# A change to a kernel

A Trainium2 kernel in Tile. Each change is traced through the code before it is run; then its result is given, and at the end why.

## The inputs

From the reference program:

~~~python
D_MODEL = 1024
BATCH = 1
SEQ = 512
DEPTH = 2
N_MIXERS = 2
D_FF = 2816
HG_HEADS = 8
HG_KEY = D_MODEL // HG_HEADS
HG_VAL = D_MODEL // HG_HEADS
HG_CHUNK = 64
FOX_HEADS = 16
FOX_HEAD_DIM = D_MODEL // FOX_HEADS
Q_BLOCK = 128
N_HG_LAYERS = (DEPTH + 1) // 2
N_FOX_LAYERS = DEPTH // 2
EPS = 1e-6
MASK_VALUE = -1e30
MIN_GATE = 1e-30
kernel_name = "hgrn2_fox_macaron_interleaved"
_drawn_inputs = setup_inputs
def setup_inputs(seed: int = 0) -> dict:
    key = jax.random.key(seed)
    ks = jax.random.split(key, 16)
    f32 = jnp.float32
    D = D_MODEL
    def w(k, shape, fan_in):
        return jax.random.normal(k, shape, f32) * (fan_in ** -0.5)
    return {
        "x": jax.random.normal(ks[0], (BATCH, SEQ, D), f32),
        "norm_g": 1.0 + 0.05 * jax.random.normal(ks[1], (DEPTH, 3, D), f32),
        "ffn_w_in": w(ks[2], (DEPTH, 2, D, 2 * D_FF), D),
        "ffn_w_out": w(ks[3], (DEPTH, 2, D_FF, D), D_FF),
        "hg_w_in": w(ks[4], (N_HG_LAYERS, D, 4 * D), D),
        "hg_lb_logits": 0.5 * jax.random.normal(ks[5], (N_HG_LAYERS, HG_HEADS * HG_KEY), f32),
        "hg_out_norm_g": 1.0 + 0.05 * jax.random.normal(ks[6], (N_HG_LAYERS, HG_VAL), f32),
        "hg_w_out": w(ks[7], (N_HG_LAYERS, D, D), D),
        "fox_w_in": w(ks[8], (N_FOX_LAYERS, D, 4 * D + FOX_HEADS), D),
        "fox_b_f": 2.0 + 0.5 * jax.random.normal(ks[9], (N_FOX_LAYERS, FOX_HEADS), f32),
        "fox_q_norm_g": 1.0 + 0.05 * jax.random.normal(ks[10], (N_FOX_LAYERS, FOX_HEAD_DIM), f32),
        "fox_k_norm_g": 1.0 + 0.05 * jax.random.normal(ks[11], (N_FOX_LAYERS, FOX_HEAD_DIM), f32),
        "fox_w_out": w(ks[12], (N_FOX_LAYERS, D, D), D),
    }
def setup_inputs(seed=0):
    import zlib
    import numpy as np
    out = dict(_drawn_inputs(seed))
    spreads = {}
    factors = {'fox_q_norm_g': 7.744, 'fox_k_norm_g': 8.0}
    for name, (base, spread) in spreads.items():
        noise = np.random.default_rng([zlib.crc32(name.encode()), seed]).standard_normal(out[name].shape)
        drawn = base * np.exp(spread * noise) if base else spread * noise
        out[name] = __import__('jax').numpy.asarray(drawn.astype(out[name].dtype))
    for name, factor in factors.items():
        out[name] = (out[name] * factor).astype(out[name].dtype)
    return out
~~~

## The kernel

This version passes the check below. Parts that the changes do not touch are left out, as marked.

~~~python
import math
from contextlib import ExitStack
import numpy as np
import concourse.bass as bass
import concourse.tile as tile
from concourse import mybir
from concourse._compat import with_exitstack
F32 = mybir.dt.float32
F32R = mybir.dt.float32r
AF = mybir.ActivationFunctionType
ALU = mybir.AluOpType
AX = mybir.AxisListType
PSUM = bass.MemoryType.PSUM
P = 128
D = 1024
T = 512
H = T // 2
DFF = 2816
NK = D // P
NF = DFF // P
NT = T // P
HG_H = 8
FH = 16
FD = 64
# ... lines 25 to 27 left out
LEVELS = (1, 2, 4, 8, 16)
@with_exitstack
def trunk(ctx: ExitStack, tc: tile.TileContext, a):
    nc = tc.nc
    MM = nc.tensor.matmul
    const = ctx.enter_context(tc.tile_pool(name="const", bufs=1))
# ... lines 34 to 42 stand in the diff
            slot = turn_of[tag]
            turn_of[tag] += 1
        n = math.prod(shape)
        whole = BYTES.get(tag, 4096) // 4
        t = sb.tile([P, whole], dt, tag=f"{tag}{slot % BUFS[tag]}", name=name, bufs=1)[:, :n]
        if len(shape) == 1:
            return t
        names = "abcd"[:len(shape)]
# ... lines 51 to 62 stand in the diff
    ident = const.tile([P, P], F32, name="ident")
    nc.scalar.dma_start(ident, a["ident"])
    gn = at("y", [P], "gn")
    nc.scalar.dma_start(gn[:6 * NK], a["norm_g"].rearrange("l i (k p) -> (l i k) p", p=P))
    X = sb.tile([P, NT, D], F32, tag="X", name="X")
    for c in range(NT):
        nc.sync.dma_start(X[:, c, :], a["x"][0, c * P:(c + 1) * P, :])
# ... lines 70 to 80 left out
    wz = const.tile([P, NK, FH], F32, name="wz")
    def late_constants():
        nc.scalar.dma_start(cmask, a["cmask"])
        nc.scalar.dma_start(hgain, a["hg_out_norm_g"].rearrange("o p -> p o"))
        for half in range(2):
            hs = slice(half * FD, (half + 1) * FD)
# ... lines 87 to 90 left out
        nc.scalar.dma_start(bf, a["fox_b_f"].rearrange("o p -> p o"))
        nc.scalar.dma_start(lbl, a["hg_lb_logits"][0].rearrange("(h p) -> p h", p=P))
        nc.vector.tensor_sub(lbt, lbl, lbl)
        nc.scalar.activation(lbt, lbt, AF.Exp)
        nc.vector.reciprocal(lbl, lbt)
# ... lines 96 to 108 stand in the diff
        MM(out, lhsT=ll, rhs=rh, start=False, stop=last, skip_group_check=more)
    def rsqrt_cols(dst, src, n, inv, name):
        v = small(n, name + "v")
        nc.vector.tensor_scalar(v, src, inv, EPS, op0=ALU.mult, op1=ALU.add)
        nc.gpsimd.tensor_tensor(dst, v, nhalf[:, :n], op=ALU.pow)
    class Norm:
        def __init__(self, l, i, blocks):
            self.id, self.blocks = f"n{l}{i}", blocks
            self.g = gains[:, (l * 3 + i) * NK:(l * 3 + i + 1) * NK]
            self.B, self.h, self.l, self.gx = {}, [], [], []
        def squares(self, c, half):
            junk = at("y", [T], f"{self.id}sq{c}{half}")
            nc.scalar.activation(junk, X[:, c, half * T:(half + 1) * T], AF.Square, accum_out=ssq[:, c, half:half + 1])
        def root(self, j):
            cs = slice(2 * j, 2 * j + 2)
            nc.vector.tensor_add(var[:, cs], ssq[:, cs, 0], ssq[:, cs, 1])
            rsqrt_cols(rstd[:, cs], var[:, cs], 2, 1.0 / D, f"{self.id}r{j}")
        def scaled(self, j):
            self.ys = []
            for kh in range(2):
                for t in range(2):
                    y = at(("V2", "V3")[kh], [T], f"{self.id}y{j}{kh}{t}")
                    c = 2 * j + t
                    nc.scalar.activation(y, X[:, c, kh * T:(kh + 1) * T], AF.Copy, scale=rstd[:, c:c + 1])
                    self.ys.append(y)
        def turn(self, j, kh):
            if j == 0 and self.blocks:
                self.gx.append(at("ar", [2, 4, H], f"{self.id}g{kh}"))
            elif j == 0 and kh == 0:
                self.slot = turn_of["bh"]
                self.h = [at("bh", [2, T], f"{self.id}h{k}", F32R) for k in range(4)]
                self.l = [at("bl", [2, T], f"{self.id}l{k}", F32R) for k in range(4)]
            for kp in range(2):
                pt = psum(f"{self.id}t{j}{kh}{kp}", (2, H))
                for kk in range(2):
                    for t in range(2):
# ... lines 145 to 178 stand in the diff
        def __init__(self):
            self.early = []
            self.hooks = []
            self.mm = None
            self.post = None
    class Line:
        def __init__(self, steps):
            self.steps, self.done = steps, -1
            self.by = {}
            for n, s in enumerate(steps):
                for lead, what in s.early:
                    self.by.setdefault(max(0, n - lead), []).append(what)
        def ahead(self):
            for what in self.by.pop(0, []):
                what()
        def run(self):
            for n, s in enumerate(self.steps):
                if n and self.steps[n - 1].post:
                    self.steps[n - 1].post()
                for what in s.hooks:
                    what()
                for what in self.by.pop(n, []):
                    what()
                s.mm()
# ... lines 203 to 273 stand in the diff
                    nc.vector.tensor_mul(out, y, out)
# ... lines 275 to 320 stand in the diff
            return src[r0:r0 + n * P, mh * 512:mh * 512 + 512].rearrange("(k p) c -> p k c", p=P)
        def load(kh, mh, q, tag, name):
# ... lines 323 to 366 stand in the diff
                for t in range(2):
# ... lines 368 to 412 stand in the diff
        for p in order:
            for q in range(nq):
                s = Step()
# ... lines 416 to 453 stand in the diff
    def proj_N(norm, src, cs, nm, parts=None):
        parts = parts or [load_N(src, q, cs, nm) for q in range(4)]
        for c in range(NT):
            ts = slice(c * P, (c + 1) * P)
            o = psum(f"{nm}p{c}", kind="mm")
            for k in range(NK):
                h, l = parts[k // 2]
# ... lines 461 to 467 stand in the diff
        h, l = split(w, W_HL, [NK, P], nm)
        o = psum(nm + "p", kind="mm")
        for k in range(NK):
            mm3(o, h[:, k, :], l[:, k, :], norm.cut("h", k), norm.cut("l", k), k == 0, k == NK - 1)
        return o
    def acts():
        tiles = {}
        def get(kh, g):
            if (kh, g) not in tiles:
                tiles[kh, g] = at("ar3" if g == 2 else "ar", [2, 3 if g == 2 else 4, H], f"act{kh}{g}")
            return tiles[kh, g]
        return get
    def head_tile(act, k):
        return act(k // 4, 0)[:, :, k % 4, :]
    def halves(ap):
        return ap.rearrange("p (j t) -> p j t", j=2)
    def hgrn(norm, act, parts):
# ... lines 485 to 491 stand in the diff
            V = at("ar", [NT, 512], f"V{pr}")
            for c, pv in proj_N(norm, w_in, [2 * D + pr * 256], f"hv{pr}", parts if pr == 0 else None):
                nc.scalar.copy(V[:, c, :], pv)
                if pr == 0 and c == 1:
                    norm.turn(1, 0)
                    norm.turn(1, 1)
            Vs.append(V)
        def project(pr, mid=None):
            def temp(i, name):
                tag, slot = spare[pr % 2 * 3 + i]
                return at(tag, [2, T], name, slot=slot)
            q, f, K = temp(0, f"q{pr}"), temp(1, f"f{pr}"), temp(2, f"K{pr}")
            for e in range(2):
                h = pr * 2 + e
                wq = load_T(w_in, h * P, f"hq{h}")
                wf = load_T(w_in, D + h * P, f"hz{h}")
                pq = proj_T(norm, wq, f"hq{h}")
                sg = at("p1", [T], f"sq{h}")
# ... lines 510 to 513 left out
                nc.scalar.activation(K[:, e], pz, AF.Sigmoid, scale=-1.0)
                nc.vector.tensor_scalar(f[:, e], f[:, e], olb[:, h:h + 1], lb[:, h:h + 1], op0=ALU.mult, op1=ALU.add)
                nc.vector.tensor_scalar_max(f[:, e], f[:, e], MIN_GATE)
                nc.vector.tensor_scalar_mul(K[:, e], K[:, e], olb[:, h:h + 1])
                if e == 0 and mid is not None:
                    mid()
            if pr == 2:
# ... lines 521 to 528 stand in the diff
                for c in range(NT):
                    cs = slice(c * P, (c + 1) * P)
                    MM(pd[:, c, :], lhsT=K[:, e, cs], rhs=q[:, e, cs], start=True, stop=True)
# ... lines 532 to 538 stand in the diff
                nb = P // (2 * m)
                pl = psum(f"lv{pr}_{m}", (2 * NT, nb, m), "lv")
                Qv = Q.rearrange("p e (c b two m) -> p (e c) b two m", c=NT, two=2, m=m)
                Kc = K.rearrange("p e (c t) -> p (e c) t", c=NT)
# ... lines 543 to 546 left out
                else:
                    for b in range(nb):
                        rows = slice(2 * b * m, (2 * b + 1) * m)
                        for c in range(2 * NT):
                            MM(pl[rows, c, b, :], lhsT=Kc[:, c, rows], rhs=Qv[:, c, b, 1, :], start=True, stop=True)
                nb_ = 2 * T // (2 * m)
# ... lines 553 to 559 left out
                else:
                    nt = room[:, used:used + nb_]
                    used += nb_
                nc.vector.tensor_mul(nt, tv[:, :, 0], tv[:, :, 1])
                tot = nt
                if m < 32:
                    mk = masks[:, LEVELS.index(m), :].bitcast(mybir.dt.int32).rearrange("p (b m) -> p b m", m=m)
                    nc.vector.copy_predicated(Av[:, :, :, 1, :], mk.unsqueeze(1).to_broadcast([P, 2 * NT, nb, m]), pl)
                else:
                    for b in range(nb):
                        rows = slice(2 * b * m, (2 * b + 1) * m)
                        nc.scalar.copy(Av[rows, :, b, 1, :], pl[rows, :, b, :])
# ... lines 572 to 579 stand in the diff
                for c in range(NT - 1):
                    nc.tensor.transpose(pk[:, c, :], K[:, e, c * P:(c + 1) * P], ident)
                nc.scalar.copy(KT[:, e], pk)
                pS = psum(f"hS{pr}{e}", (NT - 1, P), "lv")
                for c in range(NT - 1):
                    MM(pS[:, c, :], lhsT=KT[:, e, c, :], rhs=V[:, c, hs], start=True, stop=True)
                nc.scalar.copy(S[:, e, 0, :], pS[:, 0, :])
                for c in range(1, NT - 1):
                    nc.vector.scalar_tensor_tensor(S[:, e, c, :], S[:, e, c - 1, :], tot[:, e * NT + c:e * NT + c + 1], pS[:, c, :],
                                                   op0=ALU.mult, op1=ALU.add)
            return S
        def values(pr, e, A, Q, S, V):
            h = pr * 2 + e
            hs = slice(e * P, (e + 1) * P)
            po = psum(f"ho{h}", (NT, P), "po" if e == 0 else "lv")
# ... lines 595 to 614 left out
        def finish(pr, ons, gs):
            for e in range(2):
                h = pr * 2 + e
                pt = psum(f"hot{h}", kind="ms")
# ... lines 619 to 623 left out
        for pr in range(HG_H // 2):
            q, f, K = nxt_in
            V = Vs[pr // 2][:, :, pr % 2 * 256:(pr % 2 + 1) * 256]
            wg = [load_T(w_in, 3 * D + (pr * 2 + e) * P, f"hg{pr * 2 + e}") for e in range(2)]
            A, Q, tot = tree(pr, q, f, K)
            g0 = gate(pr, 0, wg[0])
            S = states(pr, K, V, tot)
# ... lines 631 to 637 left out
    def fox(norm, act, parts):
        w_in = a["fox_w_in"][0]
# ... lines 640 to 644 left out
        def stack(which, i, name, shape, dt=F32R):
            tag, slot = {"QH": ("bh", b0 + i), "QL": ("bl", b0 + i), "KS": (("bh", "bl")[i], b0 + 2)}[which]
            return at(tag, shape, name, dt, slot=slot)
        def forget(pz):
            z = stack("QH", 0, "zf", [T], F32)[:FH]
            e = stack("QL", 0, "ef", [T], F32)[:FH]
            one16 = stack("KS", 0, "one16", [T], F32)[:FH]
# ... lines 652 to 654 left out
            nc.scalar.activation(e, e, AF.Exp, scale=-1.0)
            nc.scalar.activation(e, e, AF.Ln, bias=ones[:FH])
            nc.vector.scalar_tensor_tensor(e, z, 0.0, e, op0=ALU.min, op1=ALU.subtract)
            nc.vector.tensor_tensor_scan(z, one16, e, 0.0, op0=ALU.mult, op1=ALU.add)
            nc.sync.dma_start(cd, z)
        def values(gr):
            V = at("ar3", [NT, 256], f"xV{gr}")
# ... lines 662 to 668 stand in the diff
                    continue
                h, l = (at("ar", [4, n], f"xv{x}{q}", F32R, slot=ar0 + 2 * q + i) for i, x in enumerate("hl"))
                for cs, raw in ((slice(0, 256), w), (slice(256, n), wz[:, 4 * q:4 * q + 4, :])):
                    nc.scalar.activation(h[:, :, cs], raw, AF.Copy)
                    nc.vector.tensor_sub(l[:, :, cs], raw, r32(h[:, :, cs]))
                hs.append((h, l))
            zn = at("y", [NT, FH], "zn") if gr == 0 else None
            for c in range(NT):
                ts = slice(c * P, (c + 1) * P)
                pv = psum(f"xvp{gr}{c}", kind="mm")
                for k in range(NK):
                    h, l = hs[k // 4]
                    mm3(pv[:, :n], norm.cut("h", k, ts), norm.cut("l", k, ts), h[:, k % 4, :], l[:, k % 4, :], k == 0, k == NK - 1)
                nc.scalar.copy(V[:, c, :], pv[:, :256])
# ... lines 683 to 690 left out
        def attend(gr, pr, stacks, V, sgT):
            QH, QL, KS = stacks[pr]
# ... lines 693 to 721 left out
            def rest():
                po = psum(f"xo{gr}{pr}", kind="po")
                for s in range(NT):
                    N = (NT - s) * P
                    for par in range(2):
                        h = gr * 4 + pr * 2 + par
                        pT = psum(f"pT{h}{s}", kind="ms")
# ... lines 729 to 731 left out
                        if par:
                            nc.scalar.copy(PT, pT[:, :N])
                        else:
                            nc.vector.tensor_copy(PT, pT[:, :N])
                    for par in range(2):
                        rows = slice(par * FD, (par + 1) * FD)
                        MM(po[rows, s * P:], lhsT=V[:, s, (pr * 2 + par) * FD:(pr * 2 + par + 1) * FD],
                           rhs=PPs[par][:, s, s:, :].rearrange("p t q -> p (t q)"), start=s == 0, stop=s == NT - 1)
# ... lines 740 to 746 stand in the diff
                    norm.turn(1, 0)
                    norm.turn(1, 1)
                for i in range(2):
                    nc.scalar.copy(nat[i][:, c], pv[:, i * 256:(i + 1) * 256])
                sq = at("V3", [T], f"xs{gr}{c}")
                nc.scalar.activation(sq, pv, AF.Square)
                nc.vector.tensor_reduce(ss[:, c], sq.rearrange("p (h d) -> p h d", d=FD), axis=AX.X, op=ALU.add)
            rr = small(NT * 8, f"xrr{gr}")
            rsqrt_cols(rr, ss.rearrange("p c h -> p (c h)"), NT * 8, 1.0 / FD, f"xr{gr}")
            for i in range(2):
                n4 = nat[i].rearrange("p c (h d) -> p c h d", d=FD)
                r4 = rr.rearrange("p (c h) -> p c h", h=8)[:, :, 4 * i:4 * i + 4]
# ... lines 759 to 765 stand in the diff
            gate(0)
            stacks = []
            for pr in range(2):
                QH, QL, KS = (stack(x, pr, f"{x}{gr}{pr}", [2, T]) for x in ("QH", "QL", "KS"))
                for which, gcol in ((0, qgain), (1, kgain)):
                    pt = psum(f"xtp{which}{gr}{pr}", kind="ms")
                    for c in range(NT):
                        nc.tensor.transpose(pt[:, c * P:(c + 1) * P], nat[which][:, c, pr * P:(pr + 1) * P], ident)
                    for par in range(2):
                        own = slice(par * FD, (par + 1) * FD)
                        oth = slice((1 - par) * FD, (2 - par) * FD)
                        if which == 0:
                            nc.scalar.activation(QH[own, par], pt[own], AF.Copy, scale=gcol[own])
                            nc.scalar.activation(QH[oth, par], pt[own], AF.Copy, scale=gcol[own])
# ... lines 780 to 799 left out
    def feed(norm):
        seen = []
        def done(c, half):
            norm.squares(c, half)
            seen.append(c)
            mine = [x for x in seen if x // 2 == c // 2]
            if len(mine) == 4:
                norm.root(c // 2)
                if c < 2:
                    norm.scaled(0)
        return done
    def store(c, half):
        cs = slice(half * T, (half + 1) * T)
# ... lines 813 to 822 left out
    def macaron(l, i, norm, done):
        act = acts()
        nm = f"f{l}{i}"
        steps = steps_in(nm, a["ffn_w_in"][l, i], norm, act)
        turn_second(norm, steps)
        outs, first = steps_out(nm + "o", a["ffn_w_out"][l, i], NF // 2, act, 0.5, done)
# ... lines 829 to 833 left out
        for half in range(2):
# ... lines 835 to 846 left out
    s, o, first = macaron(0, 0, n0, feed(norms[0, 1]))
# ... lines 848 to 851 left out
    n0.turn(0, 1)
# ... lines 853 to 855 left out
    parts = to_mixer(s, o, first, norms[0, 1], a["hg_w_in"][0], [2 * D], "hv0")
    act = acts()
    late = hgrn(norms[0, 1], act, parts)
    n2, n3, n4 = norms[0, 2], norms[1, 0], norms[1, 1]
    ho, hf = steps_out("ho_", a["hg_w_out"][0], 4, act, 1.0, feed(n2), late=late)
    turn_first(n2, ho, hf["p3"], hf["p3"] + 1)
    s1, o1, f1 = macaron(0, 1, n2, feed(n3))
    turn_first(n3, o1, f1["p5"] + 4, f1["p3"] + 1)
    s2, o2, f2 = macaron(1, 0, n3, feed(n4))
    parts = to_mixer(ho + s1 + o1 + s2, o2, f2, n4, a["fox_w_in"][0], [0, D], "xq0")
# ... lines 866 to 873 stand in the diff
_INS = ["x", "norm_g", "ffn_w_in", "ffn_w_out", "hg_w_in", "hg_lb_logits", "hg_out_norm_g", "hg_w_out",
        "fox_w_in", "fox_b_f", "fox_q_norm_g", "fox_k_norm_g", "fox_w_out"]
def _constants():
    i = np.arange(P)
    s, t = i[:, None], i[None, :]
    masks = np.stack([((s // (2 * m) == t // (2 * m)) & (s // m % 2 == 0))[:, i // m % 2 == 1] for m in LEVELS], axis=1)
    return {
        "ident": np.eye(P, dtype=np.float32),
        "masks": np.ascontiguousarray(masks.astype(np.float32)),
# ... lines 883 to 899 left out
~~~

## The check

Each version is built for the chip and then run in the instruction-level simulator with its race detector on. The run must end, and the outputs must be finite and agree with the reference within bounds. A version can fail by a data race, a semaphore race, a deadlock, NaN or inf, wrong values, a read of memory that it has not written, or a refusal by the build. The simulator fills memory that was never written with NaN and refuses most reads of bytes that still belong to an earlier tile. Tile gives a tile its slot at its first write; tiles of one tag take their slots in the order in which the code first writes them, while other ready work may be reordered; a deadlock over slots is found when the kernel is built.

## Change 1, to the kernel above

~~~diff
--- before.py
+++ after.py
@@ -34,9 +34,9 @@
     sb = ctx.enter_context(tc.tile_pool(name="sb", bufs=1))
     ps = ctx.enter_context(tc.tile_pool(name="ps", bufs=1, space=PSUM))
     dram = ctx.enter_context(tc.tile_pool(name="dram", bufs=1, space=bass.MemoryType.DRAM))
-    BUFS = {"ar": 4, "ar3": 2, "wx": 5, "wxs": 1, "wr": 4, "wh": 4, "wl": 4, "bh": 7, "bl": 7,
-            "p1": 3, "V2": 2, "V3": 2, "y": 2, "s": 8}
-    BYTES = {"ar": 8192, "ar3": 6144, "wxs": 2048, "p1": 2048, "V2": 2048, "V3": 2048, "y": 2048, "s": 128}
+    BUFS = {"ar": 4, "ar3": 2, "wa": 5, "wb": 5, "wh": 4, "wl": 4, "bh": 7, "bl": 7,
+            "p1": 2, "V2": 2, "V3": 2, "y": 2, "s": 8}
+    BYTES = {"ar": 8192, "ar3": 6144, "p1": 2048, "V2": 2048, "V3": 2048, "y": 2048, "s": 128}
     turn_of = dict.fromkeys(BUFS, 0)
     def at(tag, shape, name, dt=F32, slot=None):
         if slot is None:
@@ -51,12 +51,13 @@
         return t.rearrange(f"p ({' '.join(names)}) -> p {' '.join(names)}", **dict(zip(names[1:], shape[1:])))
     def small(n, name):
         return at("s", [32], name)[:, :n]
-    BANKS = {"all": range(8), "mm": (0, 1, 2), "lv": (3, 4), "ms": (5, 6), "po": (7,)}
+    BANKS = {"block": range(6), "turn": (6, 7), "mm": (0, 1, 2), "lv": (3, 4), "ms": (5, 6), "po": (7,)}
     bank_turn = dict.fromkeys(BANKS, 0)
-    def psum(name, shape=(T,), kind="all"):
-        banks = BANKS[kind]
-        bank = banks[bank_turn[kind] % len(banks)]
-        bank_turn[kind] += 1
+    def psum(name, shape=(T,), kind="turn", bank=None):
+        if bank is None:
+            banks = BANKS[kind]
+            bank = banks[bank_turn[kind] % len(banks)]
+            bank_turn[kind] += 1
         return ps.tile([P, *shape], F32, tag=f"b{bank}", name=name, bufs=1)
     def r32(ap):
         return ap.bitcast(F32)
@@ -96,13 +97,19 @@
         nc.vector.tensor_mul(lbt, lbt, lbl)
         nc.vector.tensor_sub(lb, lbt, lbt)
         nc.vector.tensor_scalar(olb, lb, -1.0, 1.0, op0=ALU.mult, op1=ALU.add)
-    def split(raw, hl, shape, name):
+    def split(raw, hl, shape, name, negative=False):
         h = at(hl[0], shape, name + "h", F32R)
         l = at(hl[1], shape, name + "l", F32R)
-        nc.scalar.activation(h, raw, AF.Copy)
-        nc.vector.tensor_sub(l, raw, r32(h))
+        if negative:
+            nc.scalar.activation(h, raw, AF.Copy, scale=-1.0)
+            nc.vector.scalar_tensor_tensor(l, raw, -1.0, r32(h), op0=ALU.mult, op1=ALU.subtract)
+        else:
+            nc.scalar.activation(h, raw, AF.Copy)
+            nc.vector.tensor_sub(l, raw, r32(h))
         return h, l
     W_HL, B_HL = ("wh", "wl"), ("bh", "bl")
+    def add_dma(out, in_):
+        nc.gpsimd.dma_start(out, in_, accum_op=ALU.add)
     def mm3(out, lh, ll, rh, rl, first, last, more=False):
         MM(out, lhsT=lh, rhs=rh, start=first, stop=False, skip_group_check=more)
         MM(out, lhsT=lh, rhs=rl, start=False, stop=False, skip_group_check=more)
@@ -145,34 +152,39 @@
                         k = kp * 2 + kk
                         nc.tensor.transpose(pt[:, kk, t * P:(t + 1) * P], self.ys[kh * 2 + t][:, k * P:(k + 1) * P], ident)
                 k = kh * 4 + kp * 2
-                if self.blocks:
+                if self.blocks and j == 0:
                     nc.vector.tensor_mul(self.gx[kh][:, j, kp * 2:kp * 2 + 2, :], pt,
                                          self.g[:, k:k + 2].unsqueeze(2).to_broadcast([P, 2, H]))
+                    continue
+                if self.blocks:
+                    for kk in range(2):
+                        nc.scalar.activation(self.gx[kh][:, j, kp * 2 + kk, :], pt[:, kk, :], AF.Copy,
+                                             scale=self.g[:, k + kk:k + kk + 1])
                     continue
                 for kk in range(2):
                     g = self.g[:, k + kk:k + kk + 1]
                     h, l = (x[k // 2][:, kk, j * H:(j + 1) * H] for x in (self.h, self.l))
                     nc.scalar.activation(h, pt[:, kk, :], AF.Copy, scale=g)
                     nc.vector.scalar_tensor_tensor(l, pt[:, kk, :], g, r32(h), op0=ALU.mult, op1=ALU.subtract)
-        def block(self, name, raw):
-            self.B[name] = split(raw, B_HL, [4, H], f"{self.id}{name}")
+        def block(self, name, raw, negative=False):
+            self.B[name] = split(raw, B_HL, [4, H], f"{self.id}{name}", negative)
         def first_blocks(self):
             if self.blocks:
-                self.block("B11", self.gx[0][:, 0])
+                self.block("B11", self.gx[0][:, 0], True)
                 self.block("B21", self.gx[1][:, 0])
         def other_blocks(self):
             if not self.blocks:
                 return
             b11, b12, b21, b22 = self.gx[0][:, 0], self.gx[0][:, 1], self.gx[1][:, 0], self.gx[1][:, 1]
-            nc.vector.tensor_sub(b11, b11, b12)
+            nc.vector.tensor_sub(b11, b12, b11)
             self.block("T1", b11)
-            nc.vector.tensor_sub(b12, b22, b12)
+            nc.vector.tensor_sub(b11, b22, b11)
+            self.block("T2", b11)
+            nc.vector.tensor_sub(b12, b12, b22)
             self.block("T3", b12)
-            nc.vector.tensor_add(b11, b11, b22)
-            self.block("T2", b11)
             nc.vector.tensor_sub(b21, b21, b11)
             self.block("T4", b21)
-            self.block("B22", b22)
+            self.block("B22", b22, True)
         def cut(self, which, k, ts=slice(0, T)):
             return (self.h if which == "h" else self.l)[k // 2][:, k % 2, ts]
     class Step:
@@ -203,71 +215,60 @@
             if self.steps[-1].post:
                 self.steps[-1].post()
     def steps_in(nm, w_in, norm, act):
-        ORDER = ("p1", "p5", "p2", "p7", "p6", "p4", "p3")
         OPERAND = {"p1": "B11", "p5": "T1", "p2": "B21", "p7": "T3", "p6": "T2", "p4": "T4", "p3": "B22"}
+        RAW = {"p1": "r11", "p2": "r12", "p5": "r21", "p6": "r11", "p7": "s3", "p4": "r22", "p3": "r11"}
+        BANK = {"p1": "A", "p6": "A", "p7": "A", "p4": "A", "p2": "B", "p5": "C", "p3": "C"}
         def item(kind, j):
-            it = {"split": {}, "bank": {}}
+            it = {"split": {}}
             n_ = f"{nm}{kind}{j}"
             last = kind == "gu"
-            def src(kh, mh):
+            def fetch(w, kh, mh, issue):
                 rows = slice(kh * 512, kh * 512 + 512)
                 base = mh * (NF // 2) * P + j * 256
                 runs = [(base, 256)] if kind == "g" else [(DFF + base, 256)] if kind == "u" else [(base, P), (DFF + base, P)]
-                return [(i, w_in[rows, c:c + n].rearrange("(k p) c -> p k c", p=P), n) for i, (c, n) in enumerate(runs)]
+                for i, (c, n) in enumerate(runs):
+                    issue(w[:, :, i * n:(i + 1) * n], w_in[rows, c:c + n].rearrange("(k p) c -> p k c", p=P))
             def load(tag, kh, mh, name):
-                w = at(tag, [4, 256], n_ + name)
-                for i, ap, n in src(kh, mh):
-                    nc.sync.dma_start(w[:, :, i * n:(i + 1) * n], ap)
-                return w
-            def acc(w, kh, mh):
-                for i, ap, n in src(kh, mh):
-                    nc.gpsimd.dma_start(w[:, :, i * n:(i + 1) * n], ap, accum_op=ALU.add)
-            def begin():
-                it["r11"] = load("wr", 0, 0, "r11")
-                it["x"] = load("wx", 0, 1, "x")
+                def what():
+                    it[name] = at(tag, [4, 256], n_ + name)
+                    fetch(it[name], kh, mh, nc.sync.dma_start)
+                return what
             def sums():
-                it["s3"] = at("wx", [4, 256], n_ + "s3")
-                nc.gpsimd.tensor_add(it["s3"], it["r11"], it["x"])
-                acc(it["x"], 1, 1)
-            def load_as(name, kh, mh):
-                def what():
-                    it[name] = load("wr", kh, mh, name)
-                return what
-            RAW = {"p1": "r11", "p5": "x", "p2": "r12", "p7": "s3", "p6": "x", "p4": "r22", "p3": "x"}
+                it["s3"] = at("wb", [4, 256], n_ + "s3")
+                nc.vector.tensor_add(it["s3"], it["r11"], it["r21"])
+                fetch(it["r21"], 1, 1, add_dma)
+            def sum2():
+                nc.vector.tensor_add(it["r11"], it["r11"], it["r21"])
             def split_of(p):
                 def what():
                     it["split"][p] = split(it[RAW[p]], W_HL, [4, 256], f"{n_}{p}")
-                    if p == "p5":
-                        acc(it["x"], 0, 0)
                     if p == "p6":
-                        acc(it["x"], 1, 0)
+                        fetch(it["r11"], 1, 0, add_dma)
                 return what
             def mm(p):
                 def what():
-                    b = {"p2": "p1", "p3": "p5"}.get(p)
-                    if b is None:
-                        it["bank"][p] = psum(f"{n_}{p}", (2, H))
-                    bank = it["bank"][b or p]
+                    b = BANK[p]
+                    fresh = b not in it
+                    if fresh:
+                        it[b] = psum(f"{n_}{b}", (2, H), "block")
                     h, l = it["split"].pop(p)
                     bh, bl = norm.B[OPERAND[p]]
                     for s in range(2):
                         ss = slice(s * P, (s + 1) * P)
                         for k in range(4):
-                            mm3(bank[:, s, :], h[:, k, ss], l[:, k, ss], bh[:, k, :], bl[:, k, :],
-                                b is None and s == 0 and k == 0, s == 1 and k == 3, b is not None)
+                            mm3(it[b][:, s, :], h[:, k, ss], l[:, k, ss], bh[:, k, :], bl[:, k, :],
+                                fresh and s == 0 and k == 0, s == 1 and k == 3, not fresh)
                 return what
-            def place(mh, th):
+            def result(mh, th, make=None):
                 t0 = 2 * j
-                return act(mh, t0 // 4)[:, th, t0 % 4:t0 % 4 + (1 if last else 2), :]
-            def result(mh, th, make, ps_=None):
-                out = place(mh, th)
+                out = act(mh, t0 // 4)[:, th, t0 % 4:t0 % 4 + (1 if last else 2), :]
                 if kind == "g":
-                    if ps_ is None:
+                    if make:
                         make(out)
-                    nc.scalar.activation(out, out if ps_ is None else ps_, AF.Silu)
+                    nc.scalar.activation(out, out if make else it["A"], AF.Silu)
                     return
-                y = ps_
-                if y is None:
+                y = it["A"]
+                if make:
                     y = at("y", [2, H], f"{n_}y{mh}{th}")
                     make(y)
                 if kind == "u":
@@ -275,46 +276,56 @@
                 else:
                     nc.scalar.activation(out, y[:, 0:1, :], AF.Silu)
                     nc.vector.tensor_mul(out, y[:, 1:2, :], out)
-            def post(p):
-                bank = it["bank"]
-                def p1():
-                    it["p1s"] = at("p1", [2, H], n_ + "p1s")
-                    nc.scalar.copy(it["p1s"], bank["p1"])
-                def p2():
-                    result(0, 0, None, bank["p1"])
-                def p6():
-                    it["V2"] = V2 = at("V2", [2, H], n_ + "V2")
-                    it["V3"] = V3 = at("V3", [2, H], n_ + "V3")
-                    nc.vector.tensor_sub(V2, it["p1s"], bank["p6"])
-                    nc.vector.tensor_add(V3, bank["p7"], V2)
-                    result(1, 1, lambda out: nc.vector.scalar_tensor_tensor(out, bank["p5"], -1.0, V3[:, :out.shape[1], :],
-                                                                          op0=ALU.mult, op1=ALU.subtract))
-                def p4():
-                    result(1, 0, lambda out: nc.vector.tensor_sub(out, bank["p4"], it["V3"]))
-                def p3():
-                    result(0, 1, lambda out: nc.vector.tensor_add(out, bank["p5"], it["V2"]))
-                return {"p1": p1, "p2": p2, "p6": p6, "p4": p4, "p3": p3}.get(p)
+            def p1():
+                it["p1s"] = at("p1", [2, H], n_ + "p1s")
+                nc.scalar.copy(it["p1s"], it["A"])
+            def p2():
+                result(0, 0, lambda out: nc.vector.tensor_sub(out, it["B"], it["p1s"]))
+            def p5():
+                it["p5s"] = at("V3", [2, H], n_ + "p5s")
+                nc.scalar.copy(it["p5s"], it["C"])
+            def p6():
+                it["V2"] = at("V2", [2, H], n_ + "V2")
+                for s in range(2):
+                    nc.scalar.activation(it["V2"][:, s, :], it["A"][:, s, :], AF.Copy, scale=-1.0)
+            def p7():
+                result(1, 1, lambda out: nc.vector.tensor_add(out, it["A"], it["p5s"]))
+            def p4():
+                result(1, 0)
+            def p3():
+                result(0, 1, lambda out: nc.vector.tensor_sub(out, it["V2"], it["C"]))
+                if last or kind == "u" and j % 2:
+                    g = j // 2
+                    n = 3 if g == 2 else 4
+                    b12, b22 = act(0, g)[:, 1, :n, :], act(1, g)[:, 1, :n, :]
+                    nc.vector.tensor_sub(b12, b12, b22)
+            post = {"p1": p1, "p2": p2, "p5": p5, "p6": p6, "p7": p7, "p4": p4, "p3": p3}
             steps = {}
-            for p in ORDER:
+            for p in OPERAND:
                 s = steps[p] = Step()
-                s.mm, s.post = mm(p), post(p)
-            steps["p1"].early += [(9, begin), (6, sums)]
-            steps["p2"].early += [(8, load_as("r12", 1, 0))]
-            steps["p4"].early += [(9, load_as("r22", 1, 1))]
-            for p in ORDER:
+                s.mm, s.post = mm(p), post.get(p)
+            steps["p1"].early.append((7, load("wa", 0, 0, "r11")))
+            steps["p2"].early.append((7, load("wa", 1, 0, "r12")))
+            steps["p5"].early += [(11, load("wb", 0, 1, "r21")), (8, sums), (4, sum2)]
+            steps["p4"].early.append((7, load("wb", 1, 1, "r22")))
+            for p in OPERAND:
                 steps[p].early.append((3, split_of(p)))
             return steps
         items = [item(kind, j) for j in range(NF // 4) for kind in ("g", "u")] + [item("gu", NF // 4)]
-        lead = 2
-        out = [items[i]["p1"] for i in range(lead)] + [items[i]["p2"] for i in range(lead)]
-        for i, it in enumerate(items):
-            out += [it[p] for p in ORDER if i >= lead or p not in ("p1", "p2")]
+        seq = [(n, p) for n in range(2) for p in ("p1", "p2")]
+        for n in range(len(items)):
+            nxt = [(n + 1, p) if 1 < n + 1 < len(items) else None for p in ("p1", "p2")]
+            seq += [(n, "p5"), (n, "p6"), nxt[0], (n, "p7"), nxt[1], (n, "p4"), (n, "p3")]
+        out = [items[x[0]][x[1]] for x in seq if x]
+        out[0].hooks.append(lambda: bank_turn.update(block=0))
         return out
-    def steps_out(nm, src, n2, act, scale, done, order=("p1", "p2", "p7", "p6", "p4", "p5", "p3"), late=()):
-        OPERAND = {"p1": (0, 0), "p5": "T1", "p2": (1, 0), "p7": "T3", "p6": "T2", "p4": "T4", "p3": (1, 1)}
+    def steps_out(nm, src, n2, act, scale, done, late=()):
+        order = ("p1", "p2", "p7", "p4", "p6", "p5", "p3")
+        OPERAND = {"p1": (0, 0), "p2": (1, 0), "p7": (0, 1), "p4": (1, 0), "p6": (0, 1), "p5": (0, 0), "p3": (1, 1)}
+        BANK = {"p1": 0, "p6": 0, "p2": 2, "p5": 2, "p3": 2, "p7": 4, "p4": 4}
         pieces = [(k, min(2, n2 - k)) for k in range(0, n2, 2)]
         groups = [(k, min(4, n2 - k)) for k in range(0, n2, 4)]
-        st = {"w": {}, "x": {}, "b": {}, "bank": {}, "s1": {}}
+        st = {"w": {}, "x": {}, "b": {}, "bank": {}}
         def rows(kh, mh, q):
             k, n = pieces[q]
             r0 = (kh * n2 + k) * P
@@ -323,44 +334,48 @@
             w = at(tag, [pieces[q][1], 512], f"{nm}{name}{q}")
             nc.sync.dma_start(w, rows(kh, mh, q))
             return w
-        def acc(q, kh, mh):
-            nc.gpsimd.dma_start(st["x"][q], rows(kh, mh, q), accum_op=ALU.add)
+        far = n2 > 4
         def load_x(q):
-            st["x"][q] = load(0, 1, q, "wx" if pieces[q][1] == 2 else "wxs", "x")
-            acc(q, 0, 0)
+            st["x"][q] = load(0, 1, q, "wa" if pieces[q][1] == 2 else "p1", "x")
+            if far:
+                add_dma(st["x"][q], rows(0, 0, q))
         def load_r(p, kh, mh, q):
-            st["w"][p, q] = load(kh, mh, q, "wr", p)
-            if p == "p5":
-                nc.gpsimd.dma_start(st["w"][p, q], rows(1, 1, q), accum_op=ALU.add)
+            st["w"][p, q] = load(kh, mh, q, "wb", p)
+            if far and p == "p5":
+                add_dma(st["w"][p, q], rows(1, 1, q))
+        def to_x(p, q):
+            nc.vector.tensor_add(st["x"][q], st["x"][q], st["w"][p, q])
+        def sum1(q):
+            w = st["w"]["p5", q]
+            nc.vector.tensor_sub(w, st["x"][q], w)
         def split_w(p, q):
             raw = st["x"][q] if p in ("p7", "p6", "p3") else st["w"].pop((p, q))
             st["w"]["hl", p, q] = split(raw, W_HL, [pieces[q][1], 512], f"{nm}{p}{q}")
-            if p == "p7":
-                acc(q, 1, 1)
             if p == "p6":
-                acc(q, 1, 0)
+                if not far:
+                    sum1(q)
+                add_dma(st["x"][q], rows(1, 0, q))
         def quad(kh, th, g):
             return act(kh, g)[:, th, :groups[g][1], :]
         def blend(name, g):
             b11, b12, b21, b22 = quad(0, 0, g), quad(0, 1, g), quad(1, 0, g), quad(1, 1, g)
-            eng = nc.gpsimd if n2 > 4 else nc.vector
-            if name == "T1":
-                eng.tensor_sub(b11, b11, b12)
-            elif name == "T3":
-                eng.tensor_sub(b12, b22, b12)
+            sub = nc.vector.tensor_sub
+            if name == "T3":
+                sub(b12, b12, b22)
             elif name == "T2":
-                eng.tensor_add(b12, b11, b22)
+                sub(b12, b11, b12)
+            elif name == "T4":
+                sub(b21, b21, b12)
             else:
-                eng.tensor_sub(b21, b21, b12)
-        RAW = {"T1": (0, 0), "T3": (0, 1), "T2": (0, 1), "T4": (1, 0)}
+                sub(b11, b22, b12)
         def split_b(p, g):
-            o = OPERAND[p]
-            kh, th = RAW.get(o, o)
-            st["b"][p, g] = split(quad(kh, th, g), B_HL, [groups[g][1], H], f"{nm}b{p}{g}")
+            st["b"][p, g] = split(quad(*OPERAND[p], g), B_HL, [groups[g][1], H], f"{nm}b{p}{g}", p in ("p1", "p3"))
         def mm(p, q):
             def what():
-                if q == 0:
-                    st["bank"][p] = [psum(f"{nm}{p}{t}") for t in range(2)]
+                b = BANK[p]
+                fresh = p in ("p1", "p2", "p7", "p5")
+                if fresh and q == 0:
+                    st["bank"][b] = [psum(f"{nm}{p}{t}", bank=b + t) for t in range(2)]
                 k0, n = pieces[q]
                 h, l = st["w"].pop(("hl", p, q))
                 bh, bl = st["b"][p, k0 // 4]
@@ -368,45 +383,37 @@
                     ts = slice(t * P, (t + 1) * P)
                     for kk in range(n):
                         k = k0 + kk
-                        mm3(st["bank"][p][t], bh[:, k % 4, ts], bl[:, k % 4, ts], h[:, kk, :], l[:, kk, :], k == 0, k == n2 - 1)
+                        mm3(st["bank"][b][t], bh[:, k % 4, ts], bl[:, k % 4, ts], h[:, kk, :], l[:, kk, :],
+                            fresh and k == 0, k == n2 - 1, not fresh)
             return what
-        def add(c, half, y, by):
-            x = X[:, c, half * T:(half + 1) * T]
-            nc.vector.scalar_tensor_tensor(x, y, by, x, op0=ALU.mult, op1=ALU.add)
         def post(p):
             def what():
-                b = st["bank"][p]
                 for t in range(2):
+                    y = st["bank"][BANK[p]][t]
+                    def add(c, half, by=scale, y=y):
+                        x = X[:, c, half * T:(half + 1) * T]
+                        nc.vector.scalar_tensor_tensor(x, y, by, x, op0=ALU.mult, op1=ALU.add)
                     if p == "p1":
-                        st["p1s", t] = at("p1", [T], f"{nm}p1s{t}")
-                        nc.scalar.copy(st["p1s", t], b[t])
-                        add(t, 0, b[t], scale)
+                        add(t, 0, -scale)
                     elif p == "p2":
-                        add(t, 0, b[t], scale)
-                        done(t, 0)
+                        add(t, 0)
+                    elif p == "p7":
+                        add(t + 2, 1)
+                    elif p == "p4":
+                        add(t, 1)
                     elif p == "p6":
-                        V2 = at("V2", [T], f"{nm}V2{t}")
-                        V3 = at("V3", [T], f"{nm}V3{t}")
-                        nc.vector.tensor_sub(V2, st["p1s", t], b[t])
-                        nc.vector.tensor_add(V3, st["bank"]["p7"][t], V2)
-                        add(t, 1, V3, -scale)
-                        add(t + 2, 1, V3, -scale)
-                        add(t + 2, 0, V2, scale)
-                    elif p == "p4":
-                        add(t, 1, b[t], scale)
-                        done(t, 1)
+                        add(t, 1)
+                        add(t + 2, 1)
+                        add(t + 2, 0, -scale)
                     elif p == "p5":
-                        add(t + 2, 1, b[t], -scale)
-                        add(t + 2, 0, b[t], scale)
-                    elif p == "p3":
-                        add(t + 2, 0, b[t], scale)
-                if p in ("p5", "p6") and {"p5", "p6"} <= set(st["bank"]) and p == max("p5", "p6", key=order.index):
-                    for t in range(2):
-                        done(t + 2, 1)
-                if p == "p3":
-                    for t in range(2):
-                        done(t + 2, 0)
-            return None if p == "p7" else what
+                        add(t + 2, 1)
+                    else:
+                        add(t + 2, 0, -scale)
+                final = {"p2": (0, 0), "p6": (0, 1), "p5": (2, 1), "p3": (2, 0)}.get(p)
+                for t in range(2):
+                    if final:
+                        done(final[0] + t, final[1])
+            return what
         nq = len(pieces)
         first = {p: i * nq for i, p in enumerate(order)}
         steps = []
@@ -416,38 +423,40 @@
                 s.mm = mm(p, q)
                 s.post = post(p) if q == nq - 1 else None
                 steps.append(s)
-        def early(n, lead, what):
-            steps[n].early.append((lead, what))
-        def call(f, *args):
-            return lambda: f(*args)
-        kr = {"p1": (0, 0), "p2": (1, 0), "p4": (1, 1), "p5": (0, 1)}
+        def early(n, lead, f, *args):
+            steps[n].early.append((lead, lambda: f(*args)))
+        kr = {"p1": (0, 0), "p2": (1, 0), "p4": (1, 1), "p5": (0, 1) if far else (0, 0)}
+        ready = late[-1][0] if late else -99
+        def early_act(n, lead, needs, f, *args):
+            early(n, min(lead, n - ready) if needs else lead, f, *args)
         for p in order:
             for q in range(nq):
                 n = first[p] + q
+                if p == "p1":
+                    early(n, 8, load_x, q)
                 if p in kr:
-                    early(n, 9 if p == "p5" else 7, call(load_r, p, *kr[p], q))
-                if p == "p7":
-                    early(n, 12, call(load_x, q))
-        for g in range(len(groups)):
-            def ready(o, n, lead):
-                if late and o not in ("T1", (0, 0)):
-                    lead = min(lead, n - late[-1][0])
-                return lead
-            for name, p in (("T1", min(("p5", "p7"), key=order.index)), ("T3", "p7"), ("T2", "p6"), ("T4", "p4")):
-                n = first[p] + 2 * g
-                early(n, ready(name, n, (8 if name in ("T1", "T3") else 7 if name == "T2" else 8) if nq > 2 else 4), call(blend, name, g))
-            for p in order:
-                n = first[p] + 2 * g
-                early(n, ready(OPERAND[p], n, 4 if nq > 2 else 3), call(split_b, p, g))
-        for p in order:
-            for q in range(nq):
-                early(first[p] + q, 3, call(split_w, p, q))
+                    early(n, 9 if p == "p5" and q < 5 else 7, load_r, p, *kr[p], q)
+                if p == "p1" and not far:
+                    early(n, 4, to_x, p, q)
+                if p == "p4":
+                    early(n, 4, to_x, p, q)
+                if q % 2 == 0:
+                    g = q // 2
+                    if p == "p7" and not far:
+                        early_act(n, 4, True, blend, "T3", g)
+                    if p == "p4":
+                        early_act(n, 8 if far else 4, True, blend, "T2", g)
+                        early_act(n, 8 if far else 4, True, blend, "T4", g)
+                    if p == "p5":
+                        early_act(n, 8 if far else 4, True, blend, "T1", g)
+                    early_act(n, 4 if far else 3, p != "p1", split_b, p, g)
+                early(n, 3, split_w, p, q)
         for n, what in late:
             steps[n].hooks.append(what)
         return steps, first
     def load_N(src, q, cs, nm):
         n = 512 // len(cs)
-        w = at("wr", [2, len(cs), n], f"{nm}w{q}")
+        w = at("wb", [2, len(cs), n], f"{nm}w{q}")
         for i, c0 in enumerate(cs):
             nc.sync.dma_start(w[:, :, i, :], src[q * 256:(q + 1) * 256, c0:c0 + n].rearrange("(k p) c -> p k c", p=P))
         return split(w.rearrange("p k a c -> p k (a c)"), W_HL, [2, 512], f"{nm}s{q}")
@@ -461,7 +470,7 @@
                 mm3(o, norm.cut("h", k, ts), norm.cut("l", k, ts), h[:, k % 2, :], l[:, k % 2, :], k == 0, k == NK - 1)
             yield c, o
     def load_T(src, c0, nm):
-        w = at("wr", [NK, P], nm + "w")
+        w = at("wb", [NK, P], nm + "w")
         nc.sync.dma_start(w, src[:, c0:c0 + P].rearrange("(k p) c -> p k c", p=P))
         return w
     def proj_T(norm, w, nm):
@@ -485,7 +494,7 @@
         w_in = a["hg_w_in"][0]
         spare = [(tag, norm.slot + i) for i in (4, 5, 6) for tag in ("bh", "bl")]
         turn_of["bh"] = turn_of["bl"] = norm.slot
-        masks = at("wx", [len(LEVELS), P // 2], "masks", slot=0)
+        masks = at("wa", [len(LEVELS), P // 2], "masks", slot=0)
         nc.scalar.dma_start(masks, a["masks"])
         Vs = []
         def values_of(pr):
@@ -521,8 +530,8 @@
                 values_of(pr)
             return q, f, K
         def tree(pr, q, f, K):
-            A = at("wx", [2, NT, P], f"A{pr}", slot=1)
-            Q = at("wx", [2, T], f"Q{pr}", slot=2)
+            A = at("wa", [2, NT, P], f"A{pr}", slot=1)
+            Q = at("wa", [2, T], f"Q{pr}", slot=2)
             nc.vector.tensor_mul(Q, q, f)
             for e in range(2):
                 pd = psum(f"lvd{pr}{e}", (NT, P), "lv")
@@ -532,7 +541,7 @@
                 nc.vector.tensor_mul(A[:, e], pd, ident.unsqueeze(1).to_broadcast([P, NT, P]))
             Ac = A.rearrange("p e c t -> p (e c) t")
             tot = f.rearrange("p e t -> p (e t)")
-            room = at("wxs", [512], f"tot{pr}")
+            room = at("y", [512], f"tot{pr}")
             used = 0
             m = 1
             while m < P:
@@ -572,8 +581,8 @@
                 m *= 2
             return A, Q, tot
         def states(pr, K, V, tot):
-            KT = at("wx", [2, NT - 1, P], f"KT{pr}", slot=3)
-            S = at("wx", [2, NT - 1, P], f"S{pr}", slot=4)
+            KT = at("wa", [2, NT - 1, P], f"KT{pr}", slot=3)
+            S = at("wa", [2, NT - 1, P], f"S{pr}", slot=4)
             for e in range(2):
                 hs = slice(e * P, (e + 1) * P)
                 pk = psum(f"hk{pr}{e}", (NT - 1, P), "ms")
@@ -662,7 +671,7 @@
             n = 256 + (FH if gr == 0 else 0)
             hs = []
             for q in range(2):
-                w = at("wr", [4, 256], f"xv{gr}{q}")
+                w = at("wb", [4, 256], f"xv{gr}{q}")
                 nc.sync.dma_start(w, w_in[q * 512:(q + 1) * 512, 2 * D + gr * 256:2 * D + gr * 256 + 256].rearrange("(k p) c -> p k c", p=P))
                 if gr:
                     hs.append(split(w, W_HL, [4, 256], f"xv{gr}{q}"))
@@ -740,7 +749,7 @@
                 nc.vector.tensor_mul(head_tile(act, gr * 2 + pr), halves(po), halves(sgT[:, pr, :]))
             return rest
         for gr in range(4):
-            nat = [at("wx", [NT, 256], f"xn{gr}{i}", slot=i) for i in range(2)]
+            nat = [at("wa", [NT, 256], f"xn{gr}{i}", slot=i) for i in range(2)]
             ss = small(NT * 8, f"xss{gr}").rearrange("p (c h) -> p c h", h=8)
             for c, pv in proj_N(norm, w_in, [gr * 256, D + gr * 256], f"xq{gr}", parts if gr == 0 else None):
                 if gr == 0 and c == 1:
@@ -759,7 +768,7 @@
                 nc.vector.tensor_mul(n4, n4, r4.unsqueeze(3).to_broadcast([P, NT, 4, FD]))
             V = values(gr)
             wg = [load_T(w_in, 3 * D + gr * 256 + i * P, f"xg{gr}{i}") for i in range(2)]
-            sgT = at("wx", [2, T], f"sgT{gr}", slot=2 + gr % 3)
+            sgT = at("wa", [2, T], f"sgT{gr}", slot=2 + gr % 3)
             def gate(half, wg=wg, sgT=sgT, gr=gr):
                 pg = proj_T(norm, wg[half], f"xg{gr}{half}")
                 nc.scalar.activation(sgT[:, half, :], pg, AF.Sigmoid)
@@ -866,8 +875,7 @@
     act = acts()
     late = fox(n4, act, parts)
     n5 = norms[1, 2]
-    xo, xf = steps_out("xo_", a["fox_w_out"][0], 4, act, 1.0, feed(n5), late=late,
-                       order=("p1", "p5", "p2", "p7", "p6", "p4", "p3"))
+    xo, xf = steps_out("xo_", a["fox_w_out"][0], 4, act, 1.0, feed(n5), late=late)
     turn_first(n5, xo, xf["p3"], xf["p3"] + 1)
     s3, o3, f3 = macaron(1, 1, n5, store)
     Line(xo + s3 + o3).run()
~~~

### Trace

1. The hunks in order.
 - Pools: `wx/wxs/wr` become `wa`, `wb` (5 each); `p1` goes from 3 to 2.
 - PSUM: `block` is banks 0-5, `turn` is 6 and 7, plus an explicit `bank=`.
 - `split` gains `negative`; `add_dma` is new.
 - Norm: signs of B11, B22, T1, T3 change, and the j=1 evacuation moves to ScalarE.
 - `steps_in`: new order, weight sums, banks A/B/C shared by products, T3 made in `p3`.
 - `steps_out`: products share banks 0/1, 2/3, 4/5; X updates and blends are new.
 - Mixers: tags renamed, `room` moves to `y`, `xo` loses its own order.

2. Space. The old `wx` 5x4096 + `wxs` 2048 + `wr` 4x4096 + `p1` 3x2048 = 45056. The new 10x4096 + 2x2048 = 45056. Growth is zero. The odd x piece is [1,512] = 2048 bytes in `p1`, which fits.

3. Norm algebra. `b11 = b12 - b11` gives T1 = B12-B11. `b11 = b22 - b11` gives T2 = B22-B12+B11, after T1 was split. T3 = B12-B22 and T4 = B21-T2. B11 and B22 go in negated. For `negative`, h = -raw and l = -raw - h, so h + l = -raw. Seven `bh` tiles are made, as many as slots.

4. Weights of `steps_in`. Let A11 = r11, A12 = r12, A21 = r21, A22 = r22. s3 = A11+A21; r21 then gains A22 (S1); `sum2` makes r11 = A11+S1 = S2; after the p6 split it gains A12. Can `sum2` overtake the p1 split or s3? With p5 at b, the p1 split is at b-8, s3 at b-8, sum2 at b-4, p6 split at b-2, p3 split at b+3. s3 and the p1 split both only read r11, so their order is free. For item 0, p1 split is at -3, s3 at -4, sum2 at 0. When clamped to 0 the list follows step order, so p1's split still comes before step 4's sums.

5. Products. Bank A after p6 is -A11B11+S2T2; after p7 it is A21B11+A22T2; plus p5s = (A21+A22)(B12-B11) this is A21B12+A22B22, the (1,1) result. After p4, A holds A21B11+A22B21, the (1,0) result. `V2 - C` = A11B11 - S2T2 - S1T1 + (S2+A12)B22 = A11B12+A12B22. p2 gives B - p1s = A12B21+A11B11. All four agree with the plain product.

6. Does start behaviour spoil shared banks? A bank receives `start` only at `fresh and s == 0 and k == 0`; that clears bits over the bank, and s=1 overwrites where bits are clear. The Trainium skill's PSUM page says a matmul without first_mm accumulates where the bit is set and that engine reads leave bits alone, and it allows a synchronised read inside a group. p6, p7 and p4 therefore add onto p1. Later ones pass `skip_group_check`.

7. PSUM turns. Allocation: A0=0, B0=1, A1=2, B1=3, C0=4 (step 4), C1=5 (step 9), A2=0 (step 11; p4 of item 0 is step 7), B2=1 (13), C2=2 (16; p4 of item 1 is step 14). In the steady part, A(n) lives ten steps and its bank returns after fourteen. No cycle arises. The last item ends at p3 before out p1 takes banks 0/1.

8. Slots of `wa`. The line starts r11(0), r12(0), r11(1), r12(1), r11(2) at step 4, then r12(2) at step 6 on slot 0; r11(0) was last split at 5. In the steady part r12(n+2) comes at b+4 and r11(n)'s last read is b+3. Narrow, but released first. `wb`: r21(2) at 5 takes r21(0), split at 1; r22(1) at 7 takes s3(0), split at 3; s3(2) at 8 takes r22(0), split at 4. Closed.

9. Activation blocks. `p3` writes b12 - b22 when the group is full: j=1 for g=0, j=3 for g=1, and the last item for g=2 with n=3. p7 of the same item has already written (1,1). Hence in `steps_out` with nq=6, p7 reads T3 at 8+2g, T2 overwrites b12 at 10+2g, T4 follows in the same step after p2's split at 2+2g, and T1 = b22-T2 = B12-B11 comes at 22+2g. The order holds.

10. `steps_out` with nq=6. x = A21+A11 = S3; p7 splits at 9+q; `to_x` adds A22 at 14+q to give S2, before the p6 split; then A12. p5 is A21+A22. `wb` loads of p5 run at 21..25, the sixth at 28, after the first split at 27. x5 in `p1` stays until step 38, and no other `p1` tile rotates onto it there. The next r11 at 35 takes x0, split at 33. With nq=2, x = A21 + A11 by `to_x`, and `sum1` gives S2 - A11 = S1 from p5 loads at steps 1 and 2, before the p6 split at 5.

11. X updates. (t,0): -p1 + p2. (t,1): bank 4 after p4, plus bank 0. (t+2,1): p7 + bank 0 + p5. (t+2,0): -bank 0 - (p5+p3). These are the four results, and `done` fires after the last addend of each. p5 takes a new tile on banks 2/3 after p2's post. `scaled(0)` follows p6, ahead of the turns at p3 or p5+4.

12. `late` in the mixers. p2's split now has n=2 in `xo`, where it was 4. Could `n - ready` be negative, so that `st["b"]["p2", 0]` is missing? That needs the last fox hook at step 3 or later; those indices are in lines left out and do not settle it. `ho` had p2 at 2 already.

13. `room` in `y`: are two more `y` tiles made before `states` reads `tot`? The lines of `gate` and of the first level's `nt` are left out. The printed part shows none between. Explicit `wa` slots match the old `wx` ones: the counter is 27 at `ho` and 83 at `xo`, in both versions, so the x tiles land in the same slots.

14. The j=1 evacuation on ScalarE reads PSUM into SBUF with a [P,1] scale, which is legal. The accumulating DMAs come from GpSimd, as the skill's DMA page requires.

15. Weighing: the algebra, slots and banks close on the printed lines. Of the `wa` reuses counted in step 8, the riskiest is r12(n+2) on r11(n)'s slot, closed by the p3 split one step earlier; next are the unseen `late` indices and `y` users. A pass is forecast.

Verdict before the run: it passes the check (chance of passing: 77 in 100).

### Result

The version passed the check. It also gave the right result on a Trainium2 chip.

## Why change 1 passed

A near version was refused by the build:

~~~text
AssertionError: tensor_tensor: in0 and in1 cannot both be in PSUM; an instruction reads at most one non-scalar input from PSUM (copy one to SBUF first)
  line 207, in run: self.steps[n - 1].post()
  line 276, in p2: result(0, 0, lambda out: nc.vector.tensor_sub(out, it["B"], it["A"]))
  line 263, in result: make(out)
  line 276, in <lambda>: result(0, 0, lambda out: nc.vector.tensor_sub(out, it["B"], it["A"]))
~~~

From that version to this one (the hunks that bear on the fault; 6 others are left out):

~~~diff
--- before.py
+++ after.py
@@ -273,6 +277,12 @@
                     nc.scalar.activation(out, y[:, 0:1, :], AF.Silu)
                     nc.vector.tensor_mul(out, y[:, 1:2, :], out)
+            def p1():
+                it["p1s"] = at("p1", [2, H], n_ + "p1s")
+                nc.scalar.copy(it["p1s"], it["A"])
             def p2():
-                result(0, 0, lambda out: nc.vector.tensor_sub(out, it["B"], it["A"]))
+                result(0, 0, lambda out: nc.vector.tensor_sub(out, it["B"], it["p1s"]))
+            def p5():
+                it["p5s"] = at("V3", [2, H], n_ + "p5s")
+                nc.scalar.copy(it["p5s"], it["C"])
             def p6():
                 it["V2"] = at("V2", [2, H], n_ + "V2")
@@ -280,17 +290,23 @@
                     nc.scalar.activation(it["V2"][:, s, :], it["A"][:, s, :], AF.Copy, scale=-1.0)
             def p7():
-                result(1, 1, lambda out: nc.vector.tensor_add(out, it["C"], it["A"]))
+                result(1, 1, lambda out: nc.vector.tensor_add(out, it["A"], it["p5s"]))
             def p4():
                 result(1, 0)
             def p3():
                 result(0, 1, lambda out: nc.vector.tensor_sub(out, it["V2"], it["C"]))
-            post = {"p2": p2, "p6": p6, "p7": p7, "p4": p4, "p3": p3}
+                if last or kind == "u" and j % 2:
+                    g = j // 2
+                    n = 3 if g == 2 else 4
+                    b12, b22 = act(0, g)[:, 1, :n, :], act(1, g)[:, 1, :n, :]
+                    nc.vector.tensor_sub(b12, b12, b22)
+            post = {"p1": p1, "p2": p2, "p5": p5, "p6": p6, "p7": p7, "p4": p4, "p3": p3}
             steps = {}
             for p in OPERAND:
                 s = steps[p] = Step()
                 s.mm, s.post = mm(p), post.get(p)
-            steps["p1"].early.append((9, load("wa", 0, 0, "r11")))
+            steps["p1"].early.append((7, load("wa", 0, 0, "r11")))
             steps["p2"].early.append((7, load("wa", 1, 0, "r12")))
-            steps["p5"].early += [(9, load("wb", 0, 1, "r21")), (9, load("wb", 1, 1, "r22")), (6, sums), (5, sum2), (4, sum4)]
+            steps["p5"].early += [(11, load("wb", 0, 1, "r21")), (8, sums), (4, sum2)]
+            steps["p4"].early.append((7, load("wb", 1, 1, "r22")))
             for p in OPERAND:
                 steps[p].early.append((3, split_of(p)))
~~~

The most breakable place is the combination of shared PSUM accumulators on VectorE. `p2` needs bank B minus p1's product, and `p7` needs bank A plus p5's product, so the natural operands are two PSUM tiles.

The near version wrote `tensor_sub(out, it["B"], it["A"])` in `p2`. The build refused it: "in0 and in1 cannot both be in PSUM". Its `p7`, `tensor_add(out, it["C"], it["A"])`, has the same form; the message stops at `p2`, so that refusal is likely but not run.

Here the `p1` post does `nc.scalar.copy(it["p1s"], it["A"])` and the `p5` post does `nc.scalar.copy(it["p5s"], it["C"])`. These put one operand in SBUF, and `p2` and `p7` read `it["p1s"]` and `it["p5s"]`. `p3` takes `it["V2"]` from SBUF beside `it["C"]`.

The copies are also in time. `p1s` is taken before p6 adds onto A, and `p5s` before p3 adds onto C. In the steady part p5s is made after step b and read after b+3, while V3's two slots come back only after two items.

The rule comes from the message. The Trainium skill's PSUM page adds that the chip reads a second PSUM input as zeros and reports nothing. The kernel before change 1 was protected by its own `p1s` copy and by V2 and V3 in SBUF.

The trace in hindsight. The recounts hold: 45056 bytes on both sides, seven B tiles, a bank return after fourteen steps, and counters 27 and 83. Steps 4 to 8 decided the forecast through algebra, banks and slots. The trace used p1s and p5s in step 5 but never asked whether two PSUM operands met in one VectorE instruction, and step 14's operand check covered only the j=1 evacuation and the accumulating DMAs. The risk shown by the near run was therefore missed. Steps 12 and 13 rested on left-out lines; the pass settles both doubts, since neither a missing `st["b"]["p2", 0]` nor a lost `room` tile appeared.

To carry over. When a change moves a sum from separate products to shared PSUM accumulators, check for every two-input VectorE instruction that at most one tensor input is in PSUM, and that the SBUF copy is taken before the next product is added to that bank.
